# A change to a kernel

A Trainium2 kernel in raw Bass. Each change is traced through the code before it is run; then its result is given, and at the end why.

## The inputs

From the reference program:

~~~python
D_MODEL = 2048
BATCH = 1
SEQ = 256
DEPTH = 2
GRID_W = 64
CTX_LEN = 256
D_MIX = D_MODEL
SGU_WIDTH = D_MIX // 2
SGU_GROUPS = 8
SGU_GROUP_DIM = SGU_WIDTH // SGU_GROUPS
CHUNK = 128
ATTN_WIDTH = D_MIX - SGU_WIDTH
HEAD_DIM = 128
N_Q_HEADS = ATTN_WIDTH // HEAD_DIM
N_KV_HEADS = 2
KV_WIDTH = N_KV_HEADS * HEAD_DIM
Q_BLOCK = 128
ROPE_THETA = 10000.0
EPS = 1e-6
SPLIT_POINTS = (
    SGU_WIDTH,
    2 * SGU_WIDTH,
    3 * SGU_WIDTH,
    3 * SGU_WIDTH + ATTN_WIDTH,
    3 * SGU_WIDTH + ATTN_WIDTH + KV_WIDTH,
    3 * SGU_WIDTH + ATTN_WIDTH + 2 * KV_WIDTH,
)
KV_START = SPLIT_POINTS[3]
KV_END = SPLIT_POINTS[5]
D_IN = SPLIT_POINTS[5] + ATTN_WIDTH
DEPTH_2 = 4
N_MIXERS = 4
N_SSD = (DEPTH_2 + 3) // 4
N_FOX = (DEPTH_2 + 2) // 4
N_MLA = (DEPTH_2 + 1) // 4
N_S5 = DEPTH_2 // 4
ALPHA = (2.0 * DEPTH_2) ** 0.25
BETA = (8.0 * DEPTH_2) ** -0.25
LN_EPS = 1e-5
RMS_EPS = 1e-6
SSD_EXPAND = 2
SSD_D_INNER = SSD_EXPAND * D_MODEL
SSD_HEADDIM = 64
SSD_GROUPS = 8
def setup_inputs(seed=0):
    out = dict(first_inputs(seed))
    for name, value in second_inputs(seed + 1).items():
        if name != "x":
            out[name + "_2"] = value
    return out
def setup_inputs(seed=0):
    import zlib
    import numpy as np
    out = dict(_drawn_inputs(seed))
    spreads = {}
    factors = {'ctx': 5.32,
     'norm_w': 8.0,
     'b_mod': 6.511,
     'b_sgu': 8.0,
     'v_norm_w': 8.0,
     'q_norm_w': 8.0,
     'k_norm_w': 8.0,
     'ssd_conv_b_2': 200.0,
     'ssd_d_2': 200.0,
     'ssd_norm_w_2': 64.0,
     'mla_q_norm_2': 8.0,
     'mla_kv_norm_2': 8.0,
     's5_lambda_re_2': 64.0,
     's5_lambda_im_2': 64.0,
     's5_log_step_2': 64.0,
     's5_b_re_2': 64.0,
     's5_b_im_2': 64.0,
     's5_c_re_2': 64.0,
     's5_c_im_2': 64.0,
     's5_d_2': 8.0,
     's5_w_glu_2': 3.788,
     's5_b_glu_2': 64.0,
     'ssd_a_log_2': 2.813}
    for name, (base, spread) in spreads.items():
        noise = np.random.default_rng([zlib.crc32(name.encode()), seed]).standard_normal(out[name].shape)
        drawn = base * np.exp(spread * noise) if base else spread * noise
        out[name] = jnp.asarray(drawn.astype(out[name].dtype))
    for name, factor in factors.items():
        out[name] = (out[name] * factor).astype(out[name].dtype)
    return out
~~~

## The kernel

This version passes the check below. Parts that the changes do not touch are left out, as marked.

~~~python
import math
from contextlib import ExitStack
from dataclasses import dataclass
from typing import Any, Callable
import numpy as np
import concourse.bass as bass
from concourse import mybir
F32 = mybir.dt.float32
F32R = mybir.dt.float32r
I32 = mybir.dt.int32
ACT = mybir.ActivationFunctionType
ALU = mybir.AluOpType
AX_X = mybir.AxisListType.X
P = 128
D = 2048
KT = D // P
T = 256
TT = 2 * T
# ... lines 19 to 21 left out
CHUNK = 128
N_Q, N_KV = 8, 2
EPS_RMS, EPS_LN = 1e-6, 1e-5
# ... lines 25 to 37 left out
LATE_RING = 4
# ... lines 39 to 50 left out
    ident=P, ones=P, over_d=P, over_512=P, over_128=P, rotate=P, causal=2 * P, keep=3 * P,
# ... lines 52 to 54 left out
    at, out = 0, {}
# ... lines 56 to 62 left out
    def __init__(self, sem, count=0):
        self.sem, self.count = sem, count
# ... lines 65 to 69 left out
    def __init__(self, sem, base):
        self.sem, self.base = sem, base
    def at(self, n):
        return self.base + n
class Order:
    def __init__(self, eng, sem):
        self.eng, self.sem, self.n = eng, sem, 0
    def step(self):
        self.n = self.n + 1
        return self.n
# ... lines 80 to 95 left out
    at, out = 0, {}
# ... lines 97 to 169 left out
    first, out = first_units(), []
# ... lines 171 to 230 left out
def build(nc, ins, out):
    with ExitStack() as ctx:
# ... lines 233 to 246 left out
        norm_root = keep("norm_root", [P, T])
# ... lines 248 to 250 left out
        xT = keep("xT", [P, KT, T])
# ... lines 252 to 255 left out
        def at_work(name, shape, kb, dt=F32):
            return place(name, shape, work_at + int(kb * KB), dt)
# ... lines 258 to 260 left out
        psum_all = ctx.enter_context(nc.psum_tensor("psum_all", [P, 8 * 512], F32))
        psum = [psum_all[:, i * 512:(i + 1) * 512] for i in range(8)]
        def param(name, a=0, b=None):
            lo, hi = PARAM_AT[name]
            return params[:, lo + a:(hi if b is None else lo + b)]
        def const(name, a=0, b=None):
            lo, hi = CONST_AT[name]
            return consts[:, lo + a:(hi if b is None else lo + b)]
# ... lines 269 to 280 left out
        order = {"scalar": Order(nc.scalar, sem("scalar_order")), "vector": Order(nc.vector, sem("vector_order")),
# ... lines 282 to 290 left out
        def signal(name, n):
            if name not in signals:
                signals[name] = Signal(sem(name))
            return signals[name].take(n)
# ... lines 295 to 344 left out
        def flow(blocks, banks=4, late=0, tensor_side=None, scalar_early=None, vector_side=None,
# ... lines 346 to 374 left out
            def multiply(pe, block, tiles, g):
# ... lines 376 to 382 left out
                sums = block.shape(block.bank) if block.shape else block.bank
                for kk in tiles:
# ... lines 385 to 389 left out
                    cols = slice(t * P, (t + 1) * P)
# ... lines 391 to 489 left out
        def prepare_vector(dve):
            wait_inputs(dve)
            ident = const("ident").rearrange("p (g h v) -> p g h v", h=2, v=32)
# ... lines 493 to 529 left out
        def mod_add(dve, layer, p, panel, bank=5, conditions=2):
# ... lines 531 to 533 left out
            bias = param("b_mod", a, a + 16).rearrange("p (h b v) -> p b h v", h=2, v=2)[:, :, :, 0:conditions]
            sums = psum[bank][:, 0:16].rearrange("p (b h v) -> p b h v", h=2, v=2)[:, :, :, 0:conditions]
# ... lines 536 to 579 left out
        def late_add(dve, i):
            p = i // PAIRS
            n = late_conditions(p)
            for m in (2 * i, 2 * i + 1):
# ... lines 584 to 587 left out
                for v in range(n):
                    sums, unit = late_sums[p % 2][v], late_units[:, m % LATE_RING, :]
# ... lines 590 to 624 left out
        def early_scalar(act):
            act.wait_ge(tokens_landed, 32)
            for v, src in enumerate((xT, ctxT)):
# ... lines 628 to 637 left out
                act.activation(norm_root[:, :], psum[0][:, 0:T], ACT.Sqrt, bias=const("eps_rms")).then_inc(early_rooted.sem, 1)
                mod_copy(act, early_rows, v + 1)
            mod_copy(act, early_rows, 3)
        def early_vector(dve):
            ordered = order["vector"]
            mod_add(dve, 0, 0, 0)
            for v, src in enumerate((xT, ctxT)):
                dve.wait_ge(early_rooted.sem, early_rooted.at(v + 1))
                dve.reciprocal(norm_root[:, :], norm_root[:, :]).then_inc(ordered.sem, 1)
# ... lines 647 to 679 left out
        class Affine(Hand):
# ... lines 681 to 685 left out
            def wait_whole(self, eng, i):
                for engine, done in self.whole.items():
                    n = sum(part[2] == engine for pair in self.pairs[:i + 1] for part in pair[1])
                    if n:
                        eng.wait_ge(done.sem, done.at(n))
            def whole_scalar(self, act, i):
                src, parts = self.pairs[i][:2]
                for j, (scale, shift, engine) in enumerate(parts):
                    if engine == "act":
                        act.activation(src[:, j, :], src[:, j, :], ACT.Identity, scale=scale, bias=shift) \
                           .then_inc(self.whole["act"].sem, 1)
            def whole_vector(self, dve, i):
                src, parts = self.pairs[i][:2]
                for j, (scale, shift, engine) in enumerate(parts):
                    if engine == "dve":
                        dve.tensor_scalar(src[:, j, :], src[:, j, :], scale, shift, ALU.mult, ALU.add) \
                           .then_inc(self.whole["dve"].sem, 1)
            def make_high(self, act, i):
                self.wait_whole(act, i)
                act.activation(self.pairs[i][2], self.pairs[i][0], ACT.Copy).then_inc(self.high.sem, 1)
            def make_low(self, dve, i):
                src, _, hi, lo = self.pairs[i]
                self.wait_whole(dve, i)
                dve.wait_ge(self.high.sem, self.high.at(i + 1))
                dve.tensor_tensor(lo, src, hi.bitcast(F32), ALU.subtract).then_inc(self.low.sem, 1)
            def make_parts(self, act, ready, split, out=True):
                n = len(self.pairs)
                for i in range(n):
                    ready(act, i)
                    self.whole_scalar(act, i)
                    if out and i != 1:
                        self.make_high(act, max(i - 1, 0))
                    split(i)
                if out:
                    self.make_high(act, n - 1)
        def pair_of(a, first, k):
            return a[:, (first + k) * T:(first + k + 2) * T].rearrange("p (k t) -> p k t", t=T)
        def tile_of(a, first, k, width, offset):
# ... lines 724 to 763 stand in the diff
                    acc = self.acc[b // 8][:, :]
                    pool.wait_ge(taken["dve"], self.counts[b])
                    n = b - 1 - b // 8
                    if b % 8 > 1:
                        pool.wait_ge(self.added.sem, self.added.at(n))
                    pool.tensor_tensor(acc, acc if b % 8 > 1 else xT[:, b - 1, :], xT[:, b, :], ALU.add) \
                        .then_inc(self.added.sem, 1)
# ... lines 771 to 773 left out
                for n, (to, of, squares) in enumerate(steps.get(r, ()), r - 12):
                    pool.wait_ge(self.squared.sem, self.squared.at(squares))
                    if n:
                        pool.wait_ge(self.squares_added.sem, self.squares_added.at(n))
                    pool.tensor_tensor(to, to, of, ALU.add).then_inc(self.squares_added.sem, 1)
            def square(self, act, a, end):
                act.wait_ge(self.centred.sem, self.centred.at(end))
                act.activation(self.d[:, a:end, :], self.d[:, a:end, :], ACT.Square).then_inc(self.squared.sem, end - a)
# ... lines 782 to 788 stand in the diff
                    self.square(act, *self.at[15])
            def centre(self, dve, a, end):
                dve.wait_ge(self.half_ready.sem, self.half_ready.at(1))
                dve.wait_ge(taken["dve"], self.counts[end - 1])
                dve.tensor_tensor(self.d[:, a:end, :], xT[:, a:end, :],
                                  self.half[:, :].unsqueeze(1).broadcast_to([P, end - a, T]), ALU.subtract) \
                   .then_inc(self.centred.sem, end - a)
# ... lines 796 to 848 stand in the diff
            def wait_tile(self, pe, k):
                pe.wait_ge(self.low.sem, self.low.at(k // 2 + 1))
        class FirstInput(Affine):
            def __init__(self):
                self.affine([(tmp0_both[:, :, k, :], [(mod_col(0, KT + k, v), mod_col(0, k, v), ("act", "dve")[v])
                                                      for v in range(2)], pair_of(act_hi, 0, 2 * k), pair_of(act_lo, 0, 2 * k))
                             for k in range(KT)])
            def begin_scalar(self, act, split):
                self.make_parts(act, lambda act, i: None, lambda i: split(i // 2))
            def begin_vector(self, dve, split):
# ... lines 859 to 866 left out
        class SecondInput(Affine):
            def __init__(self, bank):
                self.sums = psum[bank]
                self.sq = [at_work(f"layer_sq_{s}", [P, 2, T], 70 + 2 * s) for s in range(2)]
                self.root, self.acc = at_work("layer_root", [P, 2, T], 74), at_work("layer_acc", [P, 2, T], 76)
                self.tmp = at_work("layer_tmp", [P, KT, T], 16)
                self.squared, self.summed = signal("tiles_squared", KT), signal("tiles_summed", 1)
                self.added = signal("ln_added", KT - 2)
                self.rooted, self.scaled = signal("tiles_rooted", 1), signal("tiles_scaled", 8)
                self.affine([((ctxT if v else self.tmp)[:, k:k + 2, :],
                              [(mod_col(1, KT + i, v), mod_col(1, i, v), "dve" if v and i % 2 else "act")
                               for i in (k, k + 1)], pair_of(act_hi, v * KT, k), pair_of(act_lo, v * KT, k))
                             for k in range(0, KT, 2) for v in range(2)])
            def square(self, act, b):
                act.wait_ge(taken["dve"], self.counts[b])
                if b >= 2:
                    act.wait_ge(self.added.sem, self.added.at(max(b - 2, 1)))
# ... lines 884 to 886 left out
            def gpsimd(self, pool, r):
                b = r - 1
                if b in range(1, KT - 1):
                    pool.wait_ge(self.squared.sem, self.squared.at(b + 1))
                    if b > 1:
                        pool.wait_ge(self.added.sem, self.added.at(b - 1))
                    pool.tensor_tensor(self.acc[:, :, :], self.acc[:, :, :] if b > 1 else self.sq[0][:, :, :],
                                       self.sq[b % 2][:, :, :], ALU.add).then_inc(self.added.sem, 1)
# ... lines 895 to 897 left out
            def begin_tensor(self, pe):
                pe.wait_ge(self.added.sem, self.added.at(KT - 2))
# ... lines 900 to 904 left out
            def begin_scalar(self, act, split):
                self.square(act, KT - 1)
                act.wait_ge(self.summed.sem, self.summed.at(1))
                act.activation(self.root[:, :, :].rearrange("p v t -> p (v t)"), self.sums, ACT.Sqrt,
                               bias=const("eps_rms")).then_inc(self.rooted.sem, 1)
                def ready(act, i):
                    act.wait_ge(self.scaled.sem, self.scaled.at(i // 4 * 2 + i % 2 + 1))
                self.make_parts(act, ready, lambda i: split(i // 2))
            def begin_vector(self, dve, split):
                ordered = order["vector"]
                dve.wait_ge(self.rooted.sem, self.rooted.at(1))
                dve.reciprocal(self.root[:, :, :], self.root[:, :, :]).then_inc(ordered.sem, 1)
                dve.wait_ge(ordered.sem, ordered.step())
                for c in range(5):
                    for v, (x, y) in enumerate(((xT, self.tmp), (ctxT, ctxT)) if c < 4 else ()):
                        dve.tensor_tensor(y[:, 4 * c:4 * c + 4, :], x[:, 4 * c:4 * c + 4, :],
                                          self.root[:, v, :].unsqueeze(1).broadcast_to([P, 4, T]), ALU.mult) \
                           .then_inc(self.scaled.sem, 1)
                    if c < 4:
                        dve.wait_ge(self.scaled.sem, self.scaled.at(2 * c + 2))
# ... lines 925 to 931 left out
        class Tokens(Hand):
            def __init__(self):
                self.high, self.low = signal("tiles_high", KT), signal("tiles_low", KT)
# ... lines 935 to 953 left out
        class LayerSlots:
            def __init__(self, lead, lag):
                at = self.at = {block: g + lead for g, block in enumerate(LAYER_ORDER)}
                n = self.n_in = len(LAYER_ORDER) + lead
                def by_slot(first, behind):
                    return {at[first, i] + behind: i for i in range(16) if (first, i) in at}
                self.k_stats, self.k_root, self.k_norm = by_slot("k", 1), by_slot("k", 2), by_slot("k", 2)
                self.k_spin, self.k_rope = by_slot("k", 2), by_slot("k", 3)
                self.v_turn, self.v_copy = by_slot("v", 1), by_slot("v", 2)
                self.q_stats, self.q_rope = by_slot("q", 1), by_slot("q", 2)
                self.score, self.maximum = by_slot("q", 2), by_slot("q", 3)
                self.exp = self.normalise = by_slot("q", 3 + lag)
                self.p_turn, self.p_copy = by_slot("q", 3 + 2 * lag), by_slot("q", 4 + 2 * lag)
                self.mix, self.gate = by_slot("q", 4 + 2 * lag), by_slot("q", 5 + 2 * lag)
                self.head_split = by_slot("q", 6 + 2 * lag)
                self.s_turn, self.s_stats = by_slot("vg", 1), by_slot("vg", 2)
                self.s_copy, self.s_mix, self.s_add = by_slot("vg", 3), by_slot("vg", 3), by_slot("vg", 4)
                self.s_gate, self.s_split = by_slot("za", 1), {min(at["za", i] + 2, n): [] for i in range(8)}
                for i in range(8):
                    self.s_split[min(at["za", i] + 2, n)].append(i)
        def layer_flow(layer, before, behind):
# ... lines 975 to 987 left out
            sq, root = at_work(f"qk_sq{layer}", [P, TT], 74), at_work(f"k_root{layer}", [P, TT], 76)
# ... lines 989 to 1002 left out
            H, G = N_Q, SGU_GROUPS
# ... lines 1004 to 1068 left out
                                           probs[0][:, tile, tokens(c)], const("ident"))
# ... lines 1070 to 1072 left out
                        one = pe.transpose(psum[4][:, col:col + P], probs[1][:, tile, tokens(c)], const("ident"))
# ... lines 1074 to 1137 left out
            def exponential(act, h):
# ... lines 1139 to 1142 left out
                for tile in range(2):
                    one = act.activation(probs[0][:, tile, :], psum[2 + tile], ACT.Exp, bias=s[:, 8 + tile:9 + tile],
                                         scale=s[:, tile:tile + 1], accum_out=s[:, 12 + tile:13 + tile])
                for tile in range(2 if not last else 0):
                    one = act.activation(probs[1][:, tile, :], psum[4][:, tile * T:tile * T + T], ACT.Exp,
                                         bias=s[:, 10 + tile:11 + tile], scale=s[:, 2 + tile:3 + tile],
# ... lines 1149 to 1155 left out
            def scalar_early(act, g):
# ... lines 1157 to 1170 left out
                if g in at_slot.q_rope:
# ... lines 1172 to 1175 left out
                    act.activation(stat[h % 2][:, 16:16 + chunks], psum[5][:, T:T + chunks], ACT.Sqrt,
                                   bias=const("eps_rms"), scale=1.0 / P).then_inc(q_rooted.sem, 1)
                if g in at_slot.exp:
                    exponential(act, at_slot.exp[g])
                if g in at_slot.s_copy:
                    i = at_slot.s_copy[g]
                    act.wait_ge(s_rooted.sem, s_rooted.at(i + 1))
                    for c in range(chunks):
                        one = act.activation(vg_t[:, tokens(c)], psum[s_bank][:, tokens(c)], ACT.Copy,
                                             scale=s_stat[:, 8 + c:9 + c])
                    one.then_inc(s_copied.sem, 1)
                if g in at_slot.s_stats:
# ... lines 1188 to 1196 left out
                    act.activation(s_stat[:, 4:4 + chunks], s_stat[:, 0:chunks], ACT.Sqrt, bias=const("eps_rms"),
                                   scale=1.0 / P).then_inc(s_squared.sem, 1)
# ... lines 1199 to 1268 left out
            def s_finish(dve, i):
# ... lines 1270 to 1274 left out
                bias = b_sgu[:, i, :].unsqueeze(1).broadcast_to([P, chunks, CHUNK])
# ... lines 1276 to 1434 left out
        def ssd():
            H, G, HG = SSD_HEADS, SSD_GROUPS, SSD_HEADS // SSD_GROUPS
# ... lines 1437 to 1443 left out
            ys, sq, root = at_work("ssd_y", [P, 4, T], 52), at_work("ssd_sq", [P, 4, T], 56), at_work("ssd_root", [P, T], 60)
# ... lines 1445 to 1457 left out
            soft, ready, turned = signal("dt_soft", 1), signal("decays_ready", 1), signal("decays_turned", 1)
# ... lines 1459 to 1463 left out
            rooted, scaled, high, low = (signal("tiles_" + n, G) for n in ("rooted", "scaled", "high", "low"))
# ... lines 1465 to 1558 left out
            def shift(act, g, part):
                if part == 0:
                    act.wait_ge(seg_landed.sem, seg_landed.at(16 * g + 16))
                for j in ((0, 1, 2), (3, 4, 5), (6, 7))[part]:
                    for k in range(3):
                        s = seg[:, j, k * P:(k + 1) * P]
                        one = act.activation(s, s, ACT.Relu, bias=src_cum[:, g * HG + j, k:k + 1], scale=-1.0)
                one.then_inc(shifted.sem, 1)
# ... lines 1567 to 1633 left out
            def vector_side(dve, slot):
# ... lines 1635 to 1657 left out
                for g in input_at.get(slot, ()):
# ... lines 1659 to 1661 left out
                    for c in range(2):
                        cols = dt_cols[:, c, g * HG:(g + 1) * HG].unsqueeze(2).broadcast_to([P, HG, 64])
# ... lines 1664 to 1671 left out
                for g in scale_at.get(slot, ()):
                    ordered = order["vector"]
                    dve.wait_ge(rooted.sem, rooted.at(g + 1))
                    dve.reciprocal(root[:, :], root[:, :]).then_inc(ordered.sem, 1)
# ... lines 1676 to 1681 left out
                    one.then_inc(scaled.sem, 1)
                for g in split_at.get(slot, ()):
                    dve.wait_ge(high.sem, high.at(g + 1))
                    cols = slice(g % 4 * 4, g % 4 * 4 + 4)
                    dve.tensor_tensor(y_lo[g // 4][:, cols, :], z_place(g)[:, :, :], y_hi[g // 4][:, cols, :].bitcast(F32),
                                      ALU.subtract).then_inc(low.sem, 1)
            def gpsimd_side(pool):
                pool.wait_ge(ready.sem, ready.at(1))
# ... lines 1690 to 1696 left out
            def take_conv(block):
                def take(act, ps):
# ... lines 1699 to 1702 left out
                    act.activation(conv_acc[i % 2][:, :], ps, ACT.Identity, scale=conv_col(block, 3),
                                   bias=param("conv_b", b, b + 1))
# ... lines 1705 to 1712 left out
            def take_dt(act, ps):
                return act.activation(dt_raw[:, :], ps, ACT.Copy)
# ... lines 1715 to 1718 left out
                if kk % 4 == 0:
                    pe.wait_ge(low.sem, low.at(kk // 4 + 1))
            blocks = []
            for kind, n in SSD_ORDER:
                take = take_dt if kind == "dt" else take_z(n) if kind == "z" else take_conv((kind, n))
                blocks.append(Block(KT, T, act_rhs(T), take, wait=None if blocks else tokens_in.wait_tile,
# ... lines 1725 to 1731 stand in the diff
        ssd()
        class CausalHeads:
            def __init__(self, name, n, slots, last_slot, z_taken, y, probs, probs_t, stat, held, v_t, v_ready):
                self.n, self.slots, self.z_taken, self.v_t, self.v_ready = n, slots, z_taken, v_t, v_ready
                self.y, self.probs, self.probs_t, self.stat, self.held = y, probs, probs_t, stat, held
                self.y_hi, self.y_lo = (a[:, KT * T:2 * KT * T].rearrange("p (k t) -> p k t", t=T)
                                        for a in (act_hi, act_lo))
                self.maxima, self.exps, self.normed = (signal("head_" + x, n) for x in ("maxima", "exps", "normed"))
                self.p_turned, self.p_copied = signal("head_p_turned", n), signal("head_p_copied", n)
                self.mixed, self.gated = signal("head_mixed", n), signal("head_gated", n)
                self.high, self.low_ready = signal("head_y_high", n), signal("head_y_low", n)
                z_at, mix_at = slots["z"], slots["mix"]
                self.first_held = next(h for h in range(n) if z_at[h] > mix_at[h])
                self.o_held = signal("head_held", n - self.first_held)
                slots["hold"] = {h: mix_at[h] + 1 for h in range(self.first_held, n)}
                slots["gate"], slots["split"] = {}, {}
                for h in range(n):
                    before = slots["gate"][h - 1] if h else 0
                    slots["gate"][h] = min(max(mix_at[h] + 1, z_at[h] + 1, before + 1), last_slot)
                    slots["split"][h] = min(slots["gate"][h] + 1, last_slot)
# ... lines 1752 to 1784 left out
            def copy(self, act, h):
# ... lines 1786 to 1788 left out
                act.activation(self.probs_t[h % 2][:, :], psum[6][:, 0:T + P], ACT.Copy).then_inc(self.p_copied.sem, 1)
            def split_high(self, act, h):
                act.wait_ge(self.gated.sem, self.gated.at(h + 1))
                act.activation(self.y_hi[:, h, :], self.y[:, h, :], ACT.Copy).then_inc(self.high.sem, 1)
# ... lines 1793 to 1804 left out
            def normalise(self, dve, h):
# ... lines 1806 to 1808 left out
                dve.reciprocal(stat[:, 6:8], stat[:, 2:4]).then_inc(ordered.sem, 1)
# ... lines 1810 to 1843 left out
        def fox():
# ... lines 1845 to 1881 left out
                pe.transpose(psum[5][:, P:T], v[:, s, P:T], const("ident")).then_inc(v_turned.sem, 1)
# ... lines 1883 to 1892 left out
            def scalar_early(act, g):
                if g == lead + 1:
# ... lines 1895 to 1898 left out
                    act.activation(e[r, :], e[r, :], ACT.Exp, scale=-1.0).then_inc(soft.sem, 1)
                if g == lead + 4:
                    act.wait_ge(turned.sem, turned.at(1))
                    act.activation(query_cum[:, :, :], psum[7][:, 0:2 * H].rearrange("p (c h) -> p c h", c=2),
                                   ACT.Copy).then_inc(query_ready.sem, 1)
                heads.scalar_steps(act, g)
                for h in heads.heads_at("copy_v", g):
# ... lines 1906 to 1908 left out
                    act.activation(v_t[h % 2][:, :], psum[5][:, 0:T], ACT.Copy).then_inc(v_copied.sem, 1)
            def decays(dve):
# ... lines 1911 to 1915 left out
                dve.tensor_tensor(t[r, :], low[r, :], cum[r, :], ALU.subtract).then_inc(ordered.sem, 1)
# ... lines 1917 to 1959 left out
            def take_f(act, ps):
                return act.activation(x[r, :], ps[r, :], ACT.Identity, bias=param("f_bias")[r, :])
            def take_part(part, h):
                def take(act, ps):
                    if h >= 2:
                        act.wait_ge(v_turned.sem, v_turned.at(h - 1))
                    return act.activation(part[:, h % 2, :], ps, ACT.Copy)
                return take
            def take_z(h):
                return lambda act, ps: act.activation(y[:, h, :], ps, ACT.Silu)
            parts = dict(q=q, k=k, v=v)
            blocks = []
            for name, h in FOX_ORDER:
# ... lines 1973 to 1979 stand in the diff
        s5_table = [at_work(f"s5_{n}", [P, S5_STATE_TILES], 79.5 + i * 0.25)
                    for i, n in enumerate(("phase", "growth", "co_re", "co_in", "lam_r", "lam_i"))]
        s5_stepped, s5_scaled, s5_waves = signal("s5_stepped", 1), signal("s5_scaled", 1), signal("s5_waves", 1)
        s5_ready = signal("s5_ready", 1)
        s5_step, s5_re, s5_im, s5_t0, s5_t1, s5_t2, s5_t3, s5_half, s5_sine, s5_e1, s5_big = (
            at_work(f"s5c_{n}", [P, S5_STATE_TILES], 8 + 0.25 * i)
            for i, n in enumerate(("step", "re", "im", "t0", "t1", "t2", "t3", "half", "sine", "e1", "big")))
        def s5_coefficients_scalar(act, part):
            if part == 0:
                act.activation(s5_step[:, :], param("log_step"), ACT.Exp).then_inc(s5_stepped.sem, 1)
            else:
# ... lines 1991 to 1993 left out
                act.activation(s5_half[:, :], s5_im[:, :], ACT.Sin, scale=0.5).then_inc(s5_waves.sem, 1)
        def s5_coefficients_vector(dve, part):
            ordered = order["vector"]
            phase, growth, co_re, co_in, lam_r, lam_i = (x[:, :] for x in s5_table)
            step, re, im, t0, t1, t2, t3, half, sine, e1, big = (
# ... lines 1999 to 2028 left out
            else:
# ... lines 2030 to 2044 left out
                dve.reciprocal(t0, t0).then_inc(ordered.sem, 1)
# ... lines 2046 to 2054 left out
        def mla():
# ... lines 2056 to 2063 left out
            root = [at_work(f"mla_root_{n}", [P, T], 59 + n) for n in range(2)]
# ... lines 2065 to 2077 left out
            squared, rooted = signal("tiles_squared", 2), signal("tiles_rooted", 2)
            stats, scaled = signal("tiles_summed", 2), signal("tiles_scaled", 2)
# ... lines 2080 to 2109 left out
            def score(pe, h):
# ... lines 2111 to 2116 left out
                for tile in range(2):
                    cols, nk = slice(tile * P, tile * P + P), P + tile * P
# ... lines 2119 to 2282 left out
            for name, h in MLA_ORDER:
                if name == "lat":
                    blocks.append(Block(KT, T, act_rhs(T), take_into(lat[:, h, :]),
                                        wait=None if blocks else norms[1].wait_tile))
                elif name == "k_pe":
                    blocks.append(Block(KT, T, act_rhs(T), take_into(k_pe[:, :])))
                elif name == "z":
                    blocks.append(Block(KT, T, act_rhs(T), take_z(h)))
                elif name == "q_pe":
                    blocks.append(Block(4, T, latent(0), take_into(q_pe[:, h, :]), wait=wait_latent(0)))
                elif name == "v":
                    blocks.append(Block(8, TT, None, take_values(h), products=multiply_values))
                else:
# ... lines 2296 to 2302 stand in the diff
        def s5():
            C = T // 2
            u, z, glu = (at_work(f"s5_{n}", [P, KT, T], 16 * i) for i, n in enumerate(("u", "z", "glu")))
            cos, sin = ([at_work(f"s5_{n}_{s}", [P, 4, C], 32 + 4 * i + 2 * s) for s in range(2)]
                        for i, n in enumerate(("cos", "sin")))
            turn, frac, va, vb, vc, vd, re_c, im_n, re_n, im_c = (
                at_work(f"s5_{n}", [P, 4, C], 40 + 2 * i)
                for i, n in enumerate(("turn", "frac", "va", "vb", "vc", "vd", "re_c", "im_n", "re_n", "im_c")))
            b_re, b_im, c_re, c_im, w_re, w_im, v_re, v_im, co_c, co_s = (
                [at_work(f"s5_{n}_{s}", [P, P], 60 + i + 0.5 * s) for s in range(2)]
                for i, n in enumerate(("b_re", "b_im", "c_re", "c_im", "w_re", "w_im", "v_re", "v_im", "co_c", "co_s")))
# ... lines 2314 to 2343 left out
            def widen(pe, k):
# ... lines 2345 to 2358 left out
                pe.transpose(psum[2][:, 3 * P:4 * P], b_im[s][:, :], const("ident")).then_inc(widened.sem, 1)
# ... lines 2360 to 2411 left out
            def turn_angles(act, k):
                if k:
                    act.wait_ge(fraction.sem, fraction.at(k))
                for q in range(4):
                    last_one = act.activation(turn[:, q, :], const("token")[:, 0:C], ACT.Copy,
                                              scale=phase[:, 4 * k + q:4 * k + q + 1])
# ... lines 2418 to 2542 left out
            def weigh(pool, k):
# ... lines 2544 to 2552 left out
                pool.tensor_tensor(frac[:, :, :], frac[:, :, :], turn[:, :, :], ALU.subtract).then_inc(fraction.sem, 1)
# ... lines 2554 to 2571 left out
                pool.tensor_tensor(co_s[s][:, :], m6[:, :], m7[:, :], ALU.subtract).then_inc(ordered.sem, 1)
# ... lines 2573 to 2579 left out
                pool.tensor_tensor(v_im[s][:, :], m6[:, :], m7[:, :], ALU.subtract).then_inc(weighted.sem, 1)
# ... lines 2581 to 2602 left out
            def wait_out(pe, kk):
                pe.wait_ge(low2.sem, low2.at(kk + 1))
            blocks = [Block(KT, T, act_rhs(T), (take_u if name == "u" else take_z)(k),
                            wait=None if (name, k) != S5_ORDER[0] else norms[2].wait_tile) for name, k in S5_ORDER]
            blocks = halves_first(blocks, lead)
            blocks += halves_first([Block(KT, T, act_rhs(T, first=KT), take_glu(b), wait=wait_y(b) if b in (0, 2) else None,
# ... lines 2609 to 2615 stand in the diff
        stage(tensor=norms[3].begin_tensor, scalar=lambda act: norms[3].begin_scalar(act, lambda i: None),
              vector=lambda dve: norms[3].begin_vector(dve, lambda i: None))
        @block.sync
        def _(sp):
            load_inputs(sp)
            stream = ins["stream"]
            n = {"split": 0, "early": 0}
            for kind, u in SEQUENCE:
                m = n[kind]
                if kind == "split":
                    if m >= RING:
                        sp.wait_ge(multiplied, m - RING + 1)
                    sp.dma_start(raw[:, m % RING, :], stream[u]).then_inc(landed[m % RING], 16)
                else:
                    if m == EARLY_RING:
                        load_tokens(sp)
                    if m >= EARLY_RING:
                        sp.wait_ge(mod_multiplied, m - EARLY_RING + 1)
# ... lines 2634 to 2640 stand in the diff
def feature_major(v):
    return np.ascontiguousarray(v.reshape(-1, P).T)
def activations(x):
    return np.ascontiguousarray(x.reshape(x.shape[0], -1, P).transpose(2, 1, 0))
def units(w):
    k, n = w.shape
# ... lines 2647 to 2655 left out
def constants():
# ... lines 2657 to 2670 left out
    parts = dict(
        ident=np.eye(P), ones=np.ones((P, P)), over_d=np.full((P, P), 1.0 / D),
# ... lines 2673 to 2676 left out
        eps_ln=col(EPS_LN), half_pi=col(math.pi / 2), token=np.tile(np.arange(T), (P, 1)),
# ... lines 2678 to 2748 left out
~~~

## The check

Each version is built for the chip and then run in the instruction-level simulator with its race detector on. The run must end, and the outputs must be finite and agree with the reference within bounds. A version can fail by a data race, a semaphore race, a deadlock, NaN or inf, wrong values, a read of memory that it has not written, or a refusal by the build. The simulator fills memory that was never written with NaN and refuses most reads of bytes that still belong to an earlier tile.

## Change 1, to the kernel above

~~~diff
--- before.py
+++ after.py
@@ -724,40 +724,55 @@
             at = (first + k) * width + offset
             return a[:, at:at + T]
         class LayerNorm(Affine):
-            def __init__(self, n, mean_bank, var_bank, out=True):
-                self.sums, self.var = [psum[mean_bank][:, i * T:i * T + T] for i in range(2)], psum[var_bank][:, 0:T]
+            PIECES = (0, 1, 12, 13, 14, 15)
+            def __init__(self, n, mean_bank, sum_bank, square_bank, root_bank, out=True):
+                self.sum_row = self.mean_row = psum[mean_bank][:, 0:T]
+                self.root_row = psum[root_bank][:, 0:T]
+                self.sum_cols = psum[sum_bank][:, 0:6]
+                self.square_cols = psum[square_bank][:, 0:2 * len(self.PIECES)].rearrange("p (c j) -> p c j", c=2)
                 self.d = at_work(f"ln_d{n}", [P, KT, T], 0)
-                self.half, self.mean, self.off = (at_work(f"ln_{name}{n}", [P, T], 48 + i)
-                                                  for i, name in enumerate(("half", "mean", "off")))
+                self.half = at_work(f"ln_half{n}", [P, T], 48)
+                self.cols = at_work(f"ln_cols{n}", [P, 32], 49)
                 self.acc = [at_work(f"ln_acc{n}_{i}", [P, T], 51 + i) for i in range(2)]
                 self.added, self.squares_added = signal("ln_added", 13), signal("ln_squares_added", 3)
                 self.half_summed, self.half_ready = signal("ln_half_summed", 1), signal("ln_half_ready", 1)
                 self.centred, self.squared = signal("ln_centred", KT), signal("tiles_squared", KT)
                 self.means, self.vars, self.spread = signal("ln_means", 1), signal("tiles_summed", 1), signal("ln_spread", 1)
                 self.rooted = signal("tiles_rooted", 1)
+                self.mean_ready, self.root_ready = signal("ln_mean_ready", 1), signal("ln_root_ready", 1)
+                self.mean_spread, self.root_spread = signal("ln_mean_spread", 1), signal("ln_root_spread", 1)
                 self.shifted, self.scaled = signal("ln_shifted", KT // 2), signal("tiles_scaled", KT // 2)
                 self.at = {10: (0, 4), 11: (4, 8), 12: (8, 12), 13: (12, 13), 14: (13, 14), 15: (14, 15)}
                 self.affine([(xT[:, k:k + 2, :], [(param("ln_g", n * KT + i, n * KT + i + 1),
-                                                   param("ln_b", n * KT + i, n * KT + i + 1), "act") for i in (k, k + 1)],
+                                                   param("ln_b", n * KT + i, n * KT + i + 1),
+                                                   "dve" if i == 1 else "act") for i in (k, k + 1)],
                               pair_of(act_hi, 0, k), pair_of(act_lo, 0, k)) for k in range(0, KT, 2)])
                 self.out = out
-            def sum(self, pe, half):
-                pe.wait_ge(self.added.sem, self.added.at((7, 13)[half]))
-                one = pe.matmul(self.sums[half], const("over_d"), self.acc[half][:, :], start=True, stop=not half)
-                if not half:
-                    one.then_inc(self.half_summed.sem, 1)
+            def column_sums(self, pe, cols, x):
+                for c in range(2):
+                    one = pe.matmul(cols[c], x[:, c * P:(c + 1) * P], const("over_d", 0, 1), start=True, stop=True)
+                return one
+            def sums_of(self, i):
+                return [self.sum_cols[:, 2 * i + c:2 * i + c + 1] for c in range(2)]
             def sum_squares(self, pe, k):
                 if k < 2:
                     pe.wait_ge(self.squares_added.sem, self.squares_added.at(3))
                 pe.wait_ge(self.squared.sem, self.squared.at(max(k + 1, 12)))
-                return pe.matmul(self.var, const("over_d"), self.d[:, k, :], start=(k == 0), stop=(k == KT - 1))
+                j = self.PIECES.index(k)
+                return self.column_sums(pe, [self.square_cols[:, c, j:j + 1] for c in range(2)], self.d[:, k, :])
             def tensor(self, pe, r):
                 if r == 9:
-                    self.sum(pe, 0)
+                    pe.wait_ge(self.added.sem, self.added.at(7))
+                    pe.matmul(self.sum_row, const("over_d"), self.acc[0][:, :], start=True, stop=True) \
+                      .then_inc(self.half_summed.sem, 1)
+                    self.column_sums(pe, self.sums_of(0), self.acc[0])
+                if r == 14:
+                    for k in (0, 1, 12):
+                        self.sum_squares(pe, k)
                 if r == 15:
-                    self.sum(pe, 1)
-                    for k in (0, 1, 12, 13, 14):
-                        self.sum_squares(pe, k)
+                    pe.wait_ge(self.added.sem, self.added.at(13))
+                    self.column_sums(pe, self.sums_of(1), self.acc[1])
+                    self.sum_squares(pe, 13)
             def gpsimd(self, pool, r):
                 b = r - 1
                 if b in range(1, 8) or b in range(9, KT - 1):
@@ -782,7 +797,7 @@
             def scalar(self, act, r):
                 if r == 10:
                     act.wait_ge(self.half_summed.sem, self.half_summed.at(1))
-                    act.activation(self.half[:, :], self.sums[0], ACT.Copy, scale=2.0).then_inc(self.half_ready.sem, 1)
+                    act.activation(self.half[:, :], self.sum_row, ACT.Copy, scale=2.0).then_inc(self.half_ready.sem, 1)
                 if r - 1 in self.at:
                     self.square(act, *self.at[r - 1])
                 if r == 15:
@@ -796,53 +811,84 @@
             def vector(self, dve, r):
                 if r in self.at:
                     self.centre(dve, *self.at[r])
+            def spread_out(self, pe, row, at):
+                for c in range(2):
+                    one = pe.matmul(row[:, c * P:(c + 1) * P],
+                                    self.cols[:, at + c:at + c + 1].broadcast_to([P, P]), const("ident"),
+                                    start=True, stop=True)
+                return one
             def begin_tensor(self, pe):
                 pe.wait_ge(taken["dve"], self.counts[KT - 1])
-                pe.matmul(self.sums[1], const("over_d"), xT[:, KT - 1, :], start=False, stop=True) \
-                  .then_inc(self.means.sem, 1)
+                self.column_sums(pe, self.sums_of(2), xT[:, KT - 1, :]).then_inc(self.means.sem, 1)
+                self.sum_squares(pe, KT - 2)
                 self.sum_squares(pe, KT - 1).then_inc(self.vars.sem, 1)
+                pe.wait_ge(self.mean_ready.sem, self.mean_ready.at(1))
+                self.spread_out(pe, self.mean_row, 6).then_inc(self.mean_spread.sem, 1)
+                pe.wait_ge(self.root_ready.sem, self.root_ready.at(1))
+                self.spread_out(pe, self.root_row, 18).then_inc(self.root_spread.sem, 1)
             def begin_scalar(self, act, split):
                 self.square(act, KT - 1, KT)
                 act.wait_ge(self.spread.sem, self.spread.at(1))
-                act.activation(norm_root[:, :], norm_root[:, :], ACT.Sqrt, bias=const("eps_ln")).then_inc(self.rooted.sem, 1)
-                def ready(act, p):
-                    act.wait_ge(self.scaled.sem, self.scaled.at(p + 1))
-                self.make_parts(act, ready, split, self.out)
+                act.activation(self.cols[:, 16:18], self.cols[:, 14:16], ACT.Sqrt, bias=const("eps_ln")) \
+                   .then_inc(self.rooted.sem, 1)
+                n = len(self.pairs)
+                for i in range(n):
+                    act.wait_ge(self.scaled.sem, self.scaled.at(i + 1))
+                    self.whole_scalar(act, i)
+                    if self.out and i != 2:
+                        self.make_high(act, i if i < 2 else i - 1)
+                    split(i)
+                if self.out:
+                    self.make_high(act, n - 1)
             def shift(self, dve, p):
                 x = xT[:, 2 * p:2 * p + 2, :]
-                dve.tensor_tensor(x, x, self.mean[:, :].unsqueeze(1).broadcast_to([P, 2, T]), ALU.subtract) \
+                dve.tensor_tensor(x, x, self.mean_row.unsqueeze(1).broadcast_to([P, 2, T]), ALU.subtract) \
                    .then_inc(self.shifted.sem, 1)
             def scale(self, dve, p):
                 x = xT[:, 2 * p:2 * p + 2, :]
                 dve.wait_ge(self.shifted.sem, self.shifted.at(p + 1))
-                dve.tensor_tensor(x, x, norm_root[:, :].unsqueeze(1).broadcast_to([P, 2, T]), ALU.mult) \
+                dve.tensor_tensor(x, x, self.root_row.unsqueeze(1).broadcast_to([P, 2, T]), ALU.mult) \
                    .then_inc(self.scaled.sem, 1)
+            def statistics(self, dve):
+                ordered = order["vector"]
+                c = [self.cols[:, 2 * i:2 * i + 2] for i in range(10)]
+                first, second, third, mean, off, square, spread, var, root, inverse = c
+                dve.wait_ge(self.means.sem, self.means.at(1))
+                dve.tensor_copy(self.cols[:, 0:6], self.sum_cols).then_inc(ordered.sem, 1)
+                dve.wait_ge(ordered.sem, ordered.step())
+                dve.tensor_tensor(mean, first, second, ALU.add).then_inc(ordered.sem, 1)
+                dve.wait_ge(ordered.sem, ordered.step())
+                dve.tensor_tensor(mean, mean, third, ALU.add).then_inc(self.mean_ready.sem, 1)
+                dve.wait_ge(self.mean_ready.sem, self.mean_ready.at(1))
+                dve.scalar_tensor_tensor(out=off, in0=first, scalar=-2.0, in1=mean, op0=ALU.mult, op1=ALU.add) \
+                   .then_inc(ordered.sem, 1)
+                dve.wait_ge(ordered.sem, ordered.step())
+                dve.tensor_tensor(square, off, off, ALU.mult)
+                dve.wait_ge(self.vars.sem, self.vars.at(1))
+                dve.reduce_sum(spread, self.square_cols, AX_X).then_inc(ordered.sem, 1)
+                dve.wait_ge(ordered.sem, ordered.step())
+                dve.tensor_tensor(var, spread, square, ALU.subtract).then_inc(self.spread.sem, 1)
+                dve.wait_ge(self.mean_spread.sem, self.mean_spread.at(1))
+                self.shift(dve, 0)
+                dve.wait_ge(self.rooted.sem, self.rooted.at(1))
+                dve.reciprocal(inverse, root).then_inc(self.root_ready.sem, 1)
+                self.shift(dve, 1)
+                dve.wait_ge(self.root_spread.sem, self.root_spread.at(1))
             def begin_vector(self, dve, split):
-                ordered = order["vector"]
                 self.centre(dve, KT - 1, KT)
-                dve.wait_ge(self.means.sem, self.means.at(1))
-                dve.scalar_tensor_tensor(out=self.mean[:, :], in0=self.half[:, :], scalar=0.5, in1=self.sums[1],
-                                         op0=ALU.mult, op1=ALU.add).then_inc(ordered.sem, 1)
-                dve.wait_ge(ordered.sem, ordered.step())
-                dve.tensor_tensor(self.off[:, :], self.mean[:, :], self.half[:, :], ALU.subtract).then_inc(ordered.sem, 1)
-                dve.wait_ge(ordered.sem, ordered.step())
-                dve.tensor_tensor(self.off[:, :], self.off[:, :], self.off[:, :], ALU.mult).then_inc(ordered.sem, 1)
-                dve.wait_ge(ordered.sem, ordered.step())
-                dve.wait_ge(self.vars.sem, self.vars.at(1))
-                dve.tensor_tensor(norm_root[:, :], self.var, self.off[:, :], ALU.subtract).then_inc(self.spread.sem, 1)
-                for p in range(2):
-                    self.shift(dve, p)
-                dve.wait_ge(self.rooted.sem, self.rooted.at(1))
-                dve.reciprocal(norm_root[:, :], norm_root[:, :]).then_inc(ordered.sem, 1)
-                dve.wait_ge(ordered.sem, ordered.step())
+                self.statistics(dve)
+                lows = {1: 0, 2: 1, 4: 2, 5: 3, 6: 4, 7: 5, 8: 6}
                 pieces = KT // 2
                 for p in range(pieces + 1):
                     if p < pieces:
                         self.scale(dve, p)
+                    if p == 0:
+                        dve.wait_ge(self.scaled.sem, self.scaled.at(1))
+                        self.whole_vector(dve, 0)
                     if p + 2 < pieces:
                         self.shift(dve, p + 2)
-                    if p >= 2 and self.out:
-                        self.make_low(dve, p - 2)
+                    if p in lows and self.out:
+                        self.make_low(dve, lows[p])
                     split(p)
                 if self.out:
                     self.make_low(dve, pieces - 1)
@@ -1725,7 +1771,7 @@
                                     place=len(blocks) % 2))
             blocks += halves_first([Block(2 * KT, T, result, lambda dve, ps, b=b: add_scaled(dve, ps, b), "dve",
                                           None if b else wait_result, place=b % 3, wide=b < KT - 1) for b in range(KT)], SSD_OUT_LEAD)
-            norms.append(LayerNorm(0, 6, 7))
+            norms.append(LayerNorm(0, 6, 7, 5, 4))
             flow(blocks, tensor_side=tensor_side, scalar_early=scalar_early, vector_side=vector_side,
                  gpsimd_side=gpsimd_side, before=tokens_in, behind=norms[0], out_at=n_in + SSD_OUT_LEAD)
         norms = []
@@ -1973,7 +2019,7 @@
                 take = take_f if name == "f" else take_z(h) if name == "z" else take_part(parts[name], h)
                 blocks.append(Block(KT, T, act_rhs(T), take, wait=None if blocks else norms[0].wait_tile, wide=True))
             blocks = halves_first(blocks, lead) + heads.output_blocks()
-            norms.append(LayerNorm(1, 4, 5))
+            norms.append(LayerNorm(1, 4, 5, 6, 7))
             flow(blocks, before=norms[0], behind=norms[1], out_at=n_in, tensor_side=tensor_side, scalar_early=scalar_early, vector_side=vector_side,
                  gpsimd_side=gpsimd_side)
         fox()
@@ -2296,7 +2342,7 @@
                     n = 0 if name == "q" else 1
                     blocks.append(Block(4, T, latent(4 * n), take_pair(q if name == "q" else k, h), wait=wait_latent(n)))
             blocks = halves_first(blocks, lead) + heads.output_blocks()
-            norms.append(LayerNorm(2, 4, 5))
+            norms.append(LayerNorm(2, 4, 5, 6, 7))
             flow(blocks, banks=3, before=norms[1], behind=norms[2], out_at=n_in, tensor_side=tensor_side, scalar_early=scalar_early, vector_side=vector_side,
                  gpsimd_side=gpsimd_side)
         mla()
@@ -2609,7 +2655,7 @@
                                           place=(0, 1, 4, 5)[b] if b < 4 else None) for b in range(KT)], LEAD["s5_glu"])
             blocks += [Block(KT, T, act_rhs(T), lambda dve, ps, b=b: add_scaled(dve, ps, b), "dve",
                              None if b else wait_out, wide=b < KT - 1) for b in range(KT)]
-            norms.append(LayerNorm(3, 4, 5, out=False))
+            norms.append(LayerNorm(3, 4, 5, 6, 7, out=False))
             flow(blocks, banks=2, before=norms[2], behind=norms[3], out_at=first_glu + KT, tensor_side=tensor_side, scalar_early=scalar_early, vector_side=vector_side,
                  gpsimd_side=gpsimd_side)
         s5()
@@ -2634,7 +2680,7 @@
                     sp.dma_start(early[:, m % EARLY_RING, :], stream[u]).then_inc(early_landed[m % EARLY_RING], 16)
                 n[kind] = m + 1
             for c in range(4):
-                sp.wait_ge(norms[3].whole["act"].sem, norms[3].whole["act"].at(4 * c + 4))
+                norms[3].wait_whole(sp, 2 * c + 1)
                 sp.dma_start(out[:, 4 * c:4 * c + 4, :], xT[:, 4 * c:4 * c + 4, :]).then_inc(written, 16)
             sp.wait_ge(written, 64)
             sp.wait_ge(stage_done, 4 * stage_count[0])
~~~

### Trace

1. Hunks in order.
- `__init__`: four banks (mean, sum, square, root); `sum_cols` [P,6], `square_cols` [P,2,6]; SBUF `cols` [P,32] at 49 KiB replaces `mean` and `off`; new signals `mean_ready`, `root_ready`, `mean_spread`, `root_spread`; tile 1's affine moves to "dve".
- `column_sums`, `sums_of`, `sum_squares`, `tensor`: one-column matmuls with the data as stationary operand; slots 9, 14, 15 rearranged.
- `scalar`: `half` is copied from `sum_row`.
- `spread_out`, `begin_tensor`, `begin_scalar`, `shift`, `scale`, `statistics`, `begin_vector`: statistics per column in `cols`, broadcast back into PSUM `mean_row` and `root_row`; new order of `make_high` and `make_low`.
- Four constructor calls: banks (6,7,5,4) and (4,5,6,7).
- Final store waits through `wait_whole`.

2. Values. `pe.matmul(cols[c], x[:, c*P:(c+1)*P], const("over_d",0,1))` gives out[token,0] = sum over partitions / D, shape [128,1], for chunks c = 0, 1. `first`, `second`, `third` are columns 0:2, 2:4, 4:6, from `acc[0]` (tiles 0 to 7), `acc[1]` (8 to 14) and tile 15. Their sum is the mean. `half` is 2·first, so `off = -2*first + mean` equals the old `mean - half`. `reduce_sum` over j adds pieces 0, 1, 12, 13, 14, 15, the same six tiles as before. The arithmetic agrees.

3. Repeated `start=True` in one bank. The Trainium skill, PSUM — Partial Sum Buffer, says such a matmul clears the written-bits of the bank but not the data. Every new matmul is start and stop at once and nothing accumulates, so older columns survive. All 6 and all 12 columns are written before `means` and `vars` fire, since that page has matmuls completing in program order.

4. `spread_out`. The stationary operand is `cols[:, at+c]` broadcast to [P,P], so out[m,n] = col[n], the right broadcast. Column 6 is `mean` (c[3] = 6:8), column 18 is `inverse` (c[9] = 18:20). The Sqrt reads 14:16 (`var`) and writes 16:18 (`root`). The step-0 stationary operand is new in `LayerNorm`; the Trainium skill does not say whether it is refused.

5. PSUM bank conflicts.
- Mean bank: PE writes `sum_row` at slot 9, ACT copies it after `half_summed`. PE overwrites it after `mean_ready`, which DVE raises later than `centre`'s wait on `half_ready`. Ordered.
- Sum bank: DVE copies after `means`; no later LayerNorm write goes there.
- Square bank: DVE reads after `vars`, raised by the last write.
- Root bank: DVE reads after `root_spread`.
- `shift(0)` reads the mean bank after `mean_spread`, while PE's next LayerNorm write is to the root bank.
- Whether the surrounding flows use these banks at the same time, including while shifts and scales still read them, lies in left-out lines.

6. PE waits moved to slot 14: `squares_added.at(3)`, `squared.at(12)`, then `squared.at(13)` for k=12. ACT squares `at[r-1]`, so (12,13) is squared at its slot 14, after DVE's centre at slot 13, which needs block 12. The adds sit at `steps.get(r)` with n from r−12; the table is left out. No cycle is visible in the printed lines.

7. `statistics`, instruction by instruction on DVE.
- Copy → wait `ordered` → `mean = first+second` → wait → `mean += third`, raising `mean_ready` → own wait on it → `off`, raising `ordered` → wait. Each read follows a wait on its writer.
- `dve.tensor_tensor(square, off, off, ALU.mult)` writes `cols[:, 10:12]` and carries no `then_inc`.
- `dve.wait_ge(self.vars.sem, ...)` waits on PE only.
- `reduce_sum(spread, ...)` writes 12:14 and raises `ordered`; DVE waits for that.
- `dve.tensor_tensor(var, spread, square, ...)` reads 10:12.
Is the write of `square` ordered before that read? No semaphore is attached to the write. The wait in between is on a later DVE instruction, `reduce_sum`. The Trainium skill, VectorE: DVE Perf Modes, warns that the pipeline flush does not make a same-engine read-after-write safe, and lists as remedies a semaphore or one intervening DVE op. Here both an intervening op and a wait on that op's completion stand between write and read; the PSUM page calls the VectorE queue strict FIFO. The intervening `reduce_sum` thus meets a remedy the page names. The old code had an increment on this very product.
- The reciprocal waits `rooted`; PE reads `inverse` after `root_ready`. The `ordered` steps taken (4) match the increments (4).

8. `cols` at 49 KiB is [P,32], inside the old `mean` area. Columns 0 to 19 are each written before being read.

9. `begin_vector` loop, `pieces` = 8. Shifts 0 and 1 come from `statistics`, shifts 2 to 7 at p = 0 to 5. `scale(p)` waits `shifted.at(p+1)`. At p=0 DVE waits `scaled.at(1)` and then writes tile 1; ACT waits the same count and writes tile 0, disjoint bytes. `lows` yields 0, 1, 2, 3, 4, 5, 6 at p = 1, 2, 4, 5, 6, 7, 8, and 7 after the loop: eight increments, in order.

10. `begin_scalar`. Highs: i=0→0, i=1→1, i=2 none, i=3→2, up to i=7→6, then 7. Eight in order. `wait_whole(act,0)`: act count 1, dve count 1. For pair i ≥ 1: act count 2i+1, dve 1; the last is 15. Deadlock test: `make_low(0)` at p=1 needs high 0, which needs `scaled` 1 and the dve part from p=0, both issued. `make_low(1)` at p=2 needs `scaled` 2, issued at p=1. `make_low(2)` at p=4 needs high 2, made at i=3, needing `scaled` 4 from p=3. `make_low(6)` at p=8 needs i=7, `scaled` 8 from p=7. ACT's `split(i)` and DVE's `split(p)` are left out; DVE now reaches `make_low(0)` before `split(1)`, and high 0 precedes ACT's `split(0)`, so no new cycle shows. The sizes taken for `whole` are set in `affine`, left out; `FirstInput` already passes mixed engines to it.

11. Final store. `wait_whole(sp, 2c+1)`: c=0 gives act 3, dve 1; c=1 act 7; c=3 act 15. These cover tiles up to 4c+3. With `out=False`, `whole_vector(dve,0)` still runs, so the dve count arrives.

12. Neighbouring hazards on `xT`. PE reads tile 15 in `column_sums`; `shift(7)` writes it after DVE waited `means`. `centre(15,16)` reads tile 15 long before `shift(7)`, with waits on later DVE work between. Pool reads of `xT` finish at `added.at(13)`, which PE waits before `means`. `shift(p+2)` beside `scale(p)` touches other tiles. PE reads `d` tiles 0 and 1 after `squares_added.at(3)`; Pool writes to `d` end there.

13. Weighing. No fault is certain from the printed lines. The riskiest new access is the read of `square` by `var`, closed by `reduce_sum(...).then_inc(ordered.sem, 1)` and the wait after it; if that is not accepted, a data race follows. Next come the two extra PSUM banks against unseen users, then the broadcast stationary operand at build. The version is expected to pass, with modest confidence.

Verdict before the run: it passes the check (chance of passing: 52 in 100).

### Result

The version passed the check. It also gave the right result on a Trainium2 chip.

## Why change 1 passed

A near version failed with a data race:

~~~text
PsumBankConflict: PSUM bank conflict (core 0): DVE READ(psum_all) and the earlier PE WRITE(psum_all) both use PSUM bank 7, partitions 0-31, and nothing orders them: the earlier instruction is PE instruction #11728 and engine DVE is only synchronized with PE instructions through #11726.
Prior Instruction I-19505 :  PE Matmult out=[dt.float32@psum_all_set+3602:[[4096, 128], [1, 1]]] in=[dt.float32@consts_50_set+256:[[2180, 128], [1, 1]], dt.float32@ln_d0_11319_set+3712:[[4096, 128], [1, 128]]] start_tensor_calc=True stop_tensor_calc=True tile_size=(128, 128) tile_position=(0, 0) 
[cut]
~~~

From that version to this one (the hunks that bear on the fault; 3 others are left out):

~~~diff
--- before.py
+++ after.py
@@ -726,9 +726,9 @@
         class LayerNorm(Affine):
             PIECES = (0, 1, 12, 13, 14, 15)
-            def __init__(self, n, row_bank, col_bank, out=True):
-                self.sum_row = psum[row_bank][:, 0:T]
-                self.root_row, self.mean_row = (psum[row_bank][:, i * T:i * T + T] for i in range(2))
-                self.sum_cols = psum[col_bank][:, 0:6]
-                self.square_cols = psum[col_bank][:, 8:8 + 2 * len(self.PIECES)].rearrange("p (c j) -> p c j", c=2)
+            def __init__(self, n, mean_bank, sum_bank, square_bank, root_bank, out=True):
+                self.sum_row = self.mean_row = psum[mean_bank][:, 0:T]
+                self.root_row = psum[root_bank][:, 0:T]
+                self.sum_cols = psum[sum_bank][:, 0:6]
+                self.square_cols = psum[square_bank][:, 0:2 * len(self.PIECES)].rearrange("p (c j) -> p c j", c=2)
                 self.d = at_work(f"ln_d{n}", [P, KT, T], 0)
                 self.half = at_work(f"ln_half{n}", [P, T], 48)
@@ -1772,5 +1772,5 @@
             blocks += halves_first([Block(2 * KT, T, result, lambda dve, ps, b=b: add_scaled(dve, ps, b), "dve",
                                           None if b else wait_result, place=b % 3, wide=b < KT - 1) for b in range(KT)], SSD_OUT_LEAD)
-            norms.append(LayerNorm(0, 6, 7))
+            norms.append(LayerNorm(0, 6, 7, 5, 4))
             flow(blocks, tensor_side=tensor_side, scalar_early=scalar_early, vector_side=vector_side,
                  gpsimd_side=gpsimd_side, before=tokens_in, behind=norms[0], out_at=n_in + SSD_OUT_LEAD)
~~~

The easiest place to break is PSUM bank sharing between PE and DVE. In `begin_tensor`, `column_sums(pe, self.sums_of(2), ...)` raises `means`, and PE goes straight on to `sum_squares(pe, KT - 2)` and `KT - 1`. DVE copies `self.sum_cols` after waiting on `means` only, so those later matmuls are unordered against the copy.

In the near version `sum_cols` and `square_cols` both lay in `psum[col_bank]`, bank 7 for `LayerNorm(0, 6, 7)`. The message shows a PE write at offset 3602 = 7·512 + 18, which is column 8 + 6 + 4: chunk 1, piece 14. It is #11728, while DVE is synchronized through #11726, so the read is likely that copy.

The message applies, and the Trainium skill, PSUM — Partial Sum Buffer, states, the rule: two engines on one bank and quadrant collide even at disjoint columns. `self.square_cols = psum[square_bank]...` with banks `(6, 7, 5, 4)` and `(4, 5, 6, 7)` prevents it: the sum bank gets no further write from this LayerNorm after `means`, and DVE reads the square bank only after `vars`. The separate `root_bank` keeps the root broadcast away from `shift(1)` reading `mean_row`; that collision is not run. The original kernel was protected the same way, with `sums` and `var` in different banks.

The trace in hindsight. Step 5 decided it: it checked each bank separately and found no later LayerNorm write to the sum bank after `means`, and the square bank read only after `vars`. Step 13 ranked the `square` read as the riskiest access; the near version's run shows bank sharing was the live danger. Steps 5, 6 and 10 rested on left-out lines: the flows' use of the banks, the `steps` table, `split` and `affine`. The result settles these for this run: the race detector accepted the `square` read, no flow conflicted on the two extra banks, no deadlock arose, and the broadcast stationary operand built and gave right values on the chip.

To carry over. When a change packs several small matmul outputs into PSUM and DVE reads one group while PE still writes another, check for each read that its wait covers every PE write to that bank that can be in flight; disjoint columns of one bank give no protection.
